# A change to a kernel

A Trainium2 kernel in Tile. Each change is traced through the code before it is run; then its result is given, and at the end why.

## The inputs

From the reference program:

~~~python
D_MODEL = 1024
BATCH = 1
SEQ = 1024
DEPTH = 1
DEC_BATCH = 8
DEC_SEQ = 4
PAST_LEN = 4096
PAGE_SIZE = 128
N_HEADS = 8
KV_HEADS = 2
GROUP = N_HEADS // KV_HEADS
HEAD_DIM = 64
Q_W = N_HEADS * HEAD_DIM
KV_W = KV_HEADS * HEAD_DIM
WINDOW = 128
REL_BUCKETS = 32
REL_MAX_DIST = 128
D_RNN = D_MODEL
RNN_BLOCKS = 16
RNN_BS = D_RNN // RNN_BLOCKS
CONV_W = 4
RG_C = 8.0
D_FF = 4 * D_MODEL
PLE_DIM = 256
EPS = 1e-6
NEG_INF = -1e30
IN_SIZES = (Q_W, KV_W, KV_W, D_RNN, D_RNN, D_MODEL, D_MODEL)
IN_COLS = sum(IN_SIZES)
IN_SPLITS = [int(s) for s in np.cumsum(IN_SIZES)[:-1]]
kernel_name = "hybrid_swa_sink_rglru_decode_step"
~~~

The reference program's inputs, by name, type and shape:

~~~text
x_prompt: float32 [1, 1024, 1024]
x_sample: float32 [8, 4, 1024]
cache_k_win: float32 [1, 8, 128, 2, 64]
cache_v_win: float32 [1, 8, 128, 2, 64]
state_conv: float32 [1, 8, 3, 1024]
state_h: float32 [1, 8, 1024]
p_prompt: float32 [1, 1, 1024, 256]
p_sample: float32 [1, 8, 4, 256]
rel_bias: float32 [32, 8]
norm1_g: float32 [1, 1024]
w_in: float32 [1, 1024, 4864]
q_norm_g: float32 [1, 64]
k_norm_g: float32 [1, 64]
sinks: float32 [1, 8]
w_o_attn: float32 [1, 512, 1024]
conv_w: float32 [1, 4, 1024]
conv_b: float32 [1, 1024]
rg_wa: float32 [1, 16, 64, 64]
rg_ba: float32 [1, 1024]
rg_wx: float32 [1, 16, 64, 64]
rg_bx: float32 [1, 1024]
rg_lambda: float32 [1, 1024]
w_o_rnn: float32 [1, 1024, 1024]
w_out: float32 [1, 1024, 1024]
norm2_g: float32 [1, 1024]
w_up: float32 [1, 1024, 4096]
w_down: float32 [1, 4096, 1024]
ple_norm_g: float32 [1, 1024]
w_ple_gate: float32 [1, 1024, 1024]
w_ple: float32 [1, 256, 1024]
~~~

## The kernel

This version passes the check below. Parts that the changes do not touch are left out, as marked.

~~~python
import heapq
import math
from collections import deque
from contextlib import ExitStack
import numpy as np
import concourse.bass as bass
import concourse.tile as tile
from concourse import mybir
from concourse._compat import with_exitstack
F32 = mybir.dt.float32
F32R = mybir.dt.float32r
AF = mybir.ActivationFunctionType
ALU = mybir.AluOpType
P = 128
D = 1024
KT = D // P
NP = 1024
NB, NT = 8, 4
NS = NB * NT
T = NP + NS
CW = T // 3
CH = [(c * CW, CW) for c in range(3)]
H, G, HD, WIN = 8, 2, 64, 128
QW, KVW = 512, 128
FF = 4096
PLE = 256
EPS = 1e-6
NEG = -1e30
UL = 384
OFF_K, OFF_V = QW, QW + KVW
OFF_XR = QW + 2 * KVW
OFF_GR, OFF_GA, OFF_GRL = OFF_XR + D, OFF_XR + 2 * D, OFF_XR + 3 * D
# ... lines 33 to 45 left out
def sample_mask():
    return np.where(np.arange(P)[:, None] // 16 == np.arange(NS)[None, :] // NT, 0.0, NEG).astype(np.float32)
class Flow:
    def __init__(self):
        self.now, self.count, self.queue = 0, 0, []
    def later(self, chunks, fn):
        heapq.heappush(self.queue, (self.now + chunks, self.count, fn))
        self.count += 1
    def run(self, steps, chunks=0):
        def resume():
            wait = next(steps, None)
            if wait is not None:
                self.later(wait, resume)
        self.later(chunks, resume)
    def step(self):
        self.now += 1
        while self.queue and self.queue[0][0] <= self.now:
            heapq.heappop(self.queue)[2]()
    def finish(self):
        while self.queue:
            self.step()
@with_exitstack
def trunk(ctx: ExitStack, tc: tile.TileContext, I, O):
    nc = tc.nc
    PE, ACT, DVE, POOL, SP = nc.tensor, nc.scalar, nc.vector, nc.gpsimd, nc.sync
    def f32(ap):
        return ap.bitcast(F32)
    ctx.enter_context(tc.manual_schedule())
    flow = Flow()
    pool = lambda name, bufs=1, **kw: ctx.enter_context(tc.tile_pool(name=name, bufs=bufs, **kw))
# ... lines 76 to 78 left out
    big = pool("big")
    early = tc.tile_pool(name="early", bufs=1)
# ... lines 81 to 84 left out
    def main_bank():
        return pm.tile([P, 512], F32, tag="m", name="m")
    def bank():
        return po.tile([P, 512], F32, tag="o", name="o")
    def chunk_tmp(tag, dt=F32, bufs=2):
        return late.tile([P, CW], dt, tag=tag, name=tag, bufs=bufs)
    coming, raws, ready = deque(), deque(), deque()
    def fetch():
        if coming:
            load, split = coming.popleft()
            raws.append((load(), split))
    def divide():
        if raws:
            raw, split = raws.popleft()
            ready.append(split(raw))
            fetch()
    def weights():
        divide()
        return ready.popleft()
    def split_w(raw, nk, low=DVE):
        hi = wpool.tile([P, KT, P], F32R, tag="wh", name="wh")
        lo = wpool.tile([P, KT, P], F32R, tag="wl", name="wl")
        ACT.copy(hi[:, :nk, :], raw[:, :nk, :])
        low.tensor_tensor(lo[:, :nk, :], raw[:, :nk, :], f32(hi[:, :nk, :]), op=ALU.subtract)
        return hi, lo
    def raw_tile():
        return wpool.tile([P, KT, P], F32, tag="wraw", name="wraw")
    def use_w(w, c0, nk=KT, r0=0, low=DVE):
        def load():
            raw = raw_tile()
            SP.dma_start(raw[:, :nk, :], w[r0:r0 + nk * P, c0:c0 + P].rearrange("(k p) c -> p k c", p=P))
            return raw
        coming.append((load, lambda raw: split_w(raw, nk, low)))
    def use_w_q(w, j):
        def load():
            raw = raw_tile()
            for g in range(G):
                c0 = (4 * g + j) * HD
                SP.dma_start(raw[:, :, g * HD:(g + 1) * HD], w[:, c0:c0 + HD].rearrange("(k p) c -> p k c", p=P))
            return raw
        coming.append((load, lambda raw: split_w(raw, KT)))
    def use_w_att(w, c0):
        def load():
            raw = raw_tile()
            for g in range(G):
                SP.dma_start(raw[g * HD:(g + 1) * HD, :4, :],
                             w[g * 256:(g + 1) * 256, c0:c0 + P].rearrange("(k p) c -> p k c", p=HD))
            return raw
        coming.append((load, lambda raw: split_w(raw, 4)))
    def use_w_rg(j):
        def load():
            raw = raw_tile()
            wr = raw[:, :2, :]
            POOL.memset(wr, 0.0)
            for i, name in enumerate(("rg_wa", "rg_wx")):
                for b in range(2):
                    o = slice(b * HD, (b + 1) * HD)
                    SP.dma_start(wr[o, i, o], I[name][0, 2 * j + b])
            return wr
        def split(wr):
            rg = big.tile([P, 4, P], F32R, tag="d5", name="rg")
            ACT.copy(rg[:, 0:2, :], wr)
            DVE.tensor_tensor(rg[:, 2:4, :], wr, f32(rg[:, 0:2, :]), op=ALU.subtract)
            return rg[:, 0:2, :], rg[:, 2:4, :]
        coming.append((load, split))
    def use_w_ple(j):
        def load():
            raw = raw_tile()[:, :2, :]
            SP.dma_start(raw, I["w_ple"][0, :, j * P:(j + 1) * P].rearrange("(k p) c -> p k c", p=P))
            return raw
        def split(raw):
            w = big.tile([P, 4, P], F32R, tag=("e7", "e0")[j % 2], name="wple")
            ACT.copy(w[:, 0:2, :], raw)
            DVE.tensor_tensor(w[:, 2:4, :], raw, f32(w[:, 0:2, :]), op=ALU.subtract)
            return w[:, 0:2, :], w[:, 2:4, :]
        coming.append((load, split))
    w_in = I["w_in"][0]
    GA_ORDER = (5, 0, 6, 4, 1, 2, 3, 7)
    use_w(w_in, OFF_K, low=POOL)
    use_w(w_in, OFF_V)
    for j in range(4):
# ... lines 166 to 184 left out
    for j in range(KT):
        gate, ple = lambda j=j: use_w(I["w_ple_gate"][0], j * P), lambda j=j: use_w_ple(j)
        for use in (gate, ple) if j < KT - 1 else (ple, gate):
            use()
    def product(ps, wk, xk, nk):
        for k in range(nk):
            wh, wl = wk(k)
            xh, xl = xk(k)
            PE.matmul(ps, wh, xh, start=k == 0, stop=False)
            PE.matmul(ps, wh, xl, start=False, stop=False)
            PE.matmul(ps, wl, xh, start=False, stop=k == nk - 1)
    def piece(w, xk, nk, c, epilogue, banks=main_bank):
        wh, wl = w
        t0, n = CH[c]
        ps = banks()[:, :n]
        product(ps, lambda k: (wh[:, k, :], wl[:, k, :]),
                lambda k: tuple(a[:, t0:t0 + n] for a in xk(k)), nk)
        epilogue(c, t0, n, ps)
    def linear(xk, nk, epilogue):
        w = weights()
        for c in range(3):
            piece(w, xk, nk, c, epilogue)
            flow.step()
    def rsqrt(r, ms, u):
        ACT.activation(r, ms, AF.Ln)
        ACT.activation(r, r, AF.Exp, scale=-0.5)
        newton(r, ms, u)
    def newton(r, ms, u):
        DVE.tensor_tensor(u, r, ms, op=ALU.mult)
        DVE.tensor_tensor(u, u, r, op=ALU.mult)
        DVE.scalar_tensor_tensor(r, u, 3.0, r, op0=ALU.subtract, op1=ALU.mult)
    ACT.preload_act_table_set("natural_log_exp_and_others")
    ident = const.tile([P, P], F32, name="ident")
    blk = const1.tile([P, P], F32R, name="blk")
    POOL.memset(f32(blk), 0.0)
    for g in range(G):
        POOL.memset(f32(blk[g * HD:(g + 1) * HD, g * HD:(g + 1) * HD]), 1.0)
    eps = const.tile([P, 1], F32, name="eps")
    POOL.memset(eps, EPS)
    xa = big.tile([P, KT, T], F32R, tag="a", name="xa")
    xb = big.tile([P, KT, T], F32R, tag="b", name="xb")
    g1 = big.tile([P, T], F32, tag="e5", name="g1")
    xp, xs = I["x_prompt"][0], I["x_sample"].rearrange("b t d -> (b t) d")
    tiles = [(t * P, P) for t in range(8)] + [(NP, NS)]
    def rows(prompt, sample, t0, n):
        return prompt[t0:t0 + n] if t0 < NP else sample
    cx = [big.tile([P, 4, T], F32, tag=f"c{i}", name=f"cx{i}") for i in range(2)]
    xin = [cx[1][:, t, :D] for t in range(4)]
    xin += [big.tile([P, T], F32, tag=f"e{t}", name="xt")[:, :D] for t in range(3)]
# ... lines 234 to 237 left out
    def load_x(t):
        t0, n = tiles[t]
        SP.dma_start(xin[t][:n], rows(xp, xs, t0, n))
    sums, root, tmp = (const1.tile([P, 9], F32, name=n) for n in ("sums", "root", "tmp"))
    POOL.memset(sums, 1.0)
    by_pool = (2, 3, 4, 6, 7)
    def squared(t):
        n = tiles[t][1]
        xt = xin[t][:n]
        ACT.activation(squares[:n], xt, AF.Square, accum_out=sums[:n, t:t + 1])
        if t in by_pool:
            POOL.tensor_tensor(xns[t][:n], xt, g1[:n, :D], op=ALU.mult)
    def roots(a, b):
        ms, r, u = (v[:, a:b] for v in (sums, root, tmp))
        DVE.tensor_scalar(ms, ms, 1.0 / D, EPS, op0=ALU.mult, op1=ALU.add)
        rsqrt(r, ms, u)
        DVE.tensor_scalar(r, r, -0.5, None, op0=ALU.mult)
    def scaled(t):
        n = tiles[t][1]
        xt, r = xns[t][:n], root[:n, t:t + 1]
        if t in by_pool:
            DVE.tensor_scalar(xt, xt, r, None, op0=ALU.mult)
        else:
            DVE.scalar_tensor_tensor(xt, xt, r, g1[:n, :D], op0=ALU.mult, op1=ALU.mult)
    def turned(t):
        t0, n = tiles[t]
        xn = xns[t]
        for h in range(2):
            ps = main_bank() if t == 1 else bank()
            pv = ps.rearrange("p (k t) -> p k t", k=4)[:, :, :n]
            for k in range(4):
                kk = 4 * h + k
                PE.transpose(pv[:, k, :], xn[:n, kk * P:(kk + 1) * P], ident[:n, :n])
            ACT.copy(xa[:, 4 * h:4 * h + 4, t0:t0 + n], pv)
            DVE.tensor_tensor(xb[:, 4 * h:4 * h + 4, t0:t0 + n], pv, f32(xa[:, 4 * h:4 * h + 4, t0:t0 + n]), op=ALU.subtract)
    def xnk(k):
        return xa[:, k, :], xb[:, k, :]
    def col(name, j, n=1):
        return vec[:, vec_at[name] + j:vec_at[name] + j + n]
    hg = const.tile([P, 2], F32, name="hg")
    qg, kg = hg[:, 0:1], hg[:, 1:2]
    sink = const.tile([P, H], F32, name="sink")
    vec = const.tile([P, 80], F32, name="vec")
    vec_at = {"g2": 0, "g3": 8, "cw": 16, "cb": 48, "ba": 56, "bx": 64, "lam": 72}
    def load_vectors():
        SP.dma_start(sink, I["sinks"][0].partition_broadcast(P))
        SP.dma_start(smask, I["c_smask"])
        vrow = const1.tile([P, P], F32, name="vrow")
        for key, name in (("g2", "norm2_g"), ("g3", "ple_norm_g"), ("cw", "conv_w"), ("cb", "conv_b"),
                          ("ba", "rg_ba"), ("bx", "rg_bx"), ("lam", "rg_lambda")):
            src = I[name][0]
            src = src.rearrange("w (j p) -> (w j) p", p=P) if key == "cw" else src.rearrange("(j p) -> j p", p=P)
            SP.dma_start(vrow[vec_at[key]:vec_at[key] + src.shape[0], :], src)
        yield 4
        ps = bank()
        PE.transpose(ps[:, :80], vrow[:80, :], ident[:80, :80])
        DVE.tensor_copy(vec, ps[:, :80])
    qh = big.tile([P, 4, T], F32R, tag="c0", name="qh")
    ql = big.tile([P, 4, T], F32R, tag="c1", name="ql")
    kh = [big.tile([P, T], F32R, tag=f"d{g}", name=f"kh{g}") for g in range(G)]
    kl = [big.tile([P, T], F32R, tag=f"d{2 + g}", name=f"kl{g}") for g in range(G)]
    for g in range(G):
        o = slice((1 - g) * HD, (2 - g) * HD)
        POOL.memset(f32(kh[g][o, :]), 0.0)
        POOL.memset(f32(kl[g][o, :]), 0.0)
    knew = const1.tile([P, NS], F32, name="knew")
    qnew = const1.tile([P, 4, NS], F32, name="qnew")
    vnew = const1.tile([NS, P], F32, name="vnew")
    def project_normalised(tag, gain, dest):
        raw = big.tile([P, T], F32, tag=tag, name="raw")
        def epilogue(c, t0, n, ps):
            i = project_normalised.count
            project_normalised.count += 1
            f = big.tile([P, 3, CW], F32, tag=("d6", "d7", "e4", "e5")[i % 2 if i < 4 else (i - 2) % 4], name="hn")
            parts = big.tile([P, 2, CW], F32R, tag=SQUARE_TAGS[i], name="parts")
            x, hi, lo = raw[:, t0:t0 + n], parts[:, 0, :n], parts[:, 1, :n]
            sq, ms, r = (f[:, k, :n] for k in range(3))
            ACT.copy(x, ps)
            ACT.activation(hi, x, AF.Square)
            POOL.tensor_tensor(sq, x, x, op=ALU.mult)
            POOL.tensor_tensor(lo, sq, f32(hi), op=ALU.subtract)
            def rest():
                b = bank()[:, :n]
                PE.matmul(b, blk, hi, start=True, stop=False)
                PE.matmul(b, blk, lo, start=False, stop=True)
                DVE.tensor_scalar(ms, b, 1.0 / HD, EPS, op0=ALU.mult, op1=ALU.add)
                ACT.activation(r, ms, AF.Ln)
                ACT.activation(r, r, AF.Exp, scale=-0.5)
                yield 1
                newton(r, ms, sq)
                DVE.scalar_tensor_tensor(x, x, gain, r, op0=ALU.mult, op1=ALU.mult)
                yield 1
                dest(c, t0, n, x)
            flow.run(rest(), 2)
        return epilogue
    project_normalised.count = 0
    SQUARE_TAGS = ("e3", "e7", "e3") + ("e0", "e1") * 4 + ("e0", "e7", "e2", "e7")
    def put_k(c, t0, n, kn):
        for g in range(G):
            o = slice(g * HD, (g + 1) * HD)
            ACT.copy(kh[g][o, t0:t0 + n], kn[o])
            DVE.tensor_tensor(kl[g][o, t0:t0 + n], kn[o], f32(kh[g][o, t0:t0 + n]), op=ALU.subtract)
        if c == 2:
            DVE.tensor_copy(knew, kn[:, n - NS:])
            flow.later(2, lambda: window_out(kn[:, n - NS - WIN:n - NS], knew, "k"))
    def window_out(last, new, which):
        ps = bank()
        PE.transpose(ps[:, :P], last, ident)
        PE.transpose(ps[:NS, P:2 * P], new, ident)
        w = const1.tile([P, 2, P], F32, tag="win", name="win", bufs=2)
        DVE.tensor_copy(w[:, 0, :], ps[:, :P])
        DVE.tensor_copy(w[:NS, 1, :], ps[:NS, P:2 * P])
        SP.dma_start(O[f"{which}_win_prompt"].rearrange("a b w g d -> (a b w) (g d)"), w[:, 0, :])
        out = O[f"{which}_win_sample"][0].rearrange("s w g d -> s w (g d)")
        SP.dma_start(out[:, WIN - NT:, :], w[:NS, 1, :])
        SP.dma_start(out[:, :WIN - NT, :], I[f"cache_{which}_win"][0, :, NT:].rearrange("s w g d -> s w (g d)"))
        if which == "v":
            DVE.tensor_copy(vnew, w[:NS, 1, :])
    s_dram = spill.tile([KT, P, T], F32, name="s_dram")
    def gate_r(j):
        st = stream.tile([P, T], F32, tag="st", name="sgr")
        linear(xnk, KT,
               lambda c, t0, n, ps: ACT.copy(st[:, t0:t0 + n], ps))
        SP.dma_start(s_dram[j], st)
    def put_q(j):
        def put(c, t0, n, qn):
            ACT.copy(qh[:, j, t0:t0 + n], qn)
            DVE.tensor_tensor(ql[:, j, t0:t0 + n], qn, f32(qh[:, j, t0:t0 + n]), op=ALU.subtract)
            if c == 2:
                DVE.tensor_copy(qnew[:, j, :], qn[:, n - NS:])
        return put
    relb = const1.tile([64, H], F32, name="relb")
    POOL.memset(relb, 0.0)
    POOL.memset(relb[32:33, :], NEG)
    sel = stream.tile([64, UL], F32, tag="st", name="sel")
    by_dist = big.tile([H, UL], F32, tag="d4", name="by_dist")
    rev = spill.tile([H, P * UL], F32, name="rev")
    NK = WIN + NS
    smask = const1.tile([P, NS], F32, name="smask")
    sb = const1.tile([P, G, NK], F32, name="sb")
    sk = const1.tile([P, G], F32, name="sk")
    bias = []
    def by_distance():
        ps = main_bank()
        PE.matmul(ps[:H, :UL], relb, sel, start=True, stop=True)
        return ps
    def by_distance_out(ps):
        DVE.tensor_copy(by_dist, ps[:H, :UL])
        SP.dma_start(rev.rearrange("h (p u) -> h p u", u=UL), by_dist.unsqueeze(1).to_broadcast([H, P, UL]))
    def biases():
        for g in range(G):
            b = big.tile([P, 4, 2 * WIN], F32, tag=f"e{g}", name=f"bias{g}")
            SP.dma_start(b, rev[4 * g:4 * g + 4, WIN - 1:WIN - 1 + P * (UL - 1)]
                         .rearrange("h (q u) -> q h u", u=UL - 1)[:, :, :2 * WIN])
            bias.append(b)
        few = stream.tile([NT * 4, G, WIN + NT + 1], F32, tag="st", name="few")
        for t in range(NT):
            o = slice(4 * t, 4 * t + 4)
            SP.dma_start(few[o, :, :WIN + NT], rev[:, WIN - 1 - t:2 * WIN - 1 - t + NT].rearrange("(g h) k -> h g k", g=G))
            SP.dma_start(few[o, :, WIN + NT:], I["sinks"][0].rearrange("(g h o) -> h g o", g=G, o=1))
        each = stream.tile([NT * 4, NB, NT * 4], F32, tag="st", name="each")
        POOL.tensor_copy(each, ident[:NT * 4, :NT * 4].unsqueeze(1).to_broadcast([NT * 4, NB, NT * 4]))
        yield 2
        ps = bank()[:, :G * (WIN + NT + 1)].rearrange("p (g k) -> p g k", g=G)
        PE.matmul(ps, each, few, start=True, stop=True)
        DVE.tensor_copy(sb[:, :, :WIN], ps[:, :, :WIN])
        DVE.tensor_copy(sk, ps[:, :, WIN + NT])
        for g in range(G):
            DVE.tensor_tensor(sb[:, g, WIN:].rearrange("p (s t) -> p s t", t=NT),
                              smask.rearrange("p (s t) -> p s t", t=NT),
                              ps[:, g, WIN:WIN + NT].unsqueeze(1).to_broadcast([P, NB, NT]), op=ALU.add)
    vt = stream.tile([P, T], F32, tag="st", name="vt")
    load_x(0)
# ... lines 411 to 419 left out
    for g in range(G):
        go = slice(g * HD, (g + 1) * HD)
        SP.dma_start(hg[go, 0:1], I["q_norm_g"][0].rearrange("(p o) -> p o", o=1))
        SP.dma_start(hg[go, 1:2], I["k_norm_g"][0].rearrange("(p o) -> p o", o=1))
    for t in range(4, 9):
        load_x(t)
    put_kraw = project_normalised("e6", kg, put_k)
    put_v = lambda c, t0, n, ps: ACT.copy(vt[:, t0:t0 + n], ps)
    held = []
    hold = lambda *a: held.append(a)
    def release(put):
        put(*held.pop(0))
# ... lines 432 to 447 left out
    turned(3)
    POOL.tensor_scalar(qg, qg, -0.5 * HD ** -0.5, None, op0=ALU.mult)
    POOL.tensor_scalar(kg, kg, -0.5, None, op0=ALU.mult)
    release(put_kraw)
    flow.step()
    piece(w_v, xnk, KT, 0, hold)
    dist = by_distance()
# ... lines 455 to 463 left out
    by_distance_out(dist)
    flow.step()
    piece(w_k, xnk, KT, 1, hold)
    scaled(6)
# ... lines 468 to 470 left out
    release(put_kraw)
    flow.step()
    piece(w_v, xnk, KT, 1, hold)
    turned(7)
    turned(8)
    release(put_v)
    flow.step()
    piece(w_k, xnk, KT, 2, put_kraw)
    divide()
    flow.step()
    piece(w_v, xnk, KT, 2, put_v)
    flow.step()
    vh = big.tile([P, 8, P], F32R, tag="d4", name="vh")
    vl = big.tile([P, 8, P], F32R, tag="d5", name="vl")
    def turn_v():
        for h in range(2):
            ps = bank()
            for t in range(4):
                PE.transpose(ps[:, t * P:(t + 1) * P], vt[:, (4 * h + t) * P:(4 * h + t + 1) * P], ident)
            pv = ps.rearrange("p (t d) -> p t d", t=4)
            ACT.copy(vh[:, 4 * h:4 * h + 4, :], pv)
            DVE.tensor_tensor(vl[:, 4 * h:4 * h + 4, :], pv, f32(vh[:, 4 * h:4 * h + 4, :]), op=ALU.subtract)
            yield 1
        window_out(vt[:, NP - WIN:NP], vt[:, NP:], "v")
    flow.run(turn_v(), 1)
    flow.run(load_vectors(), 0)
    flow.run(biases(), 11)
    for j, tag in enumerate(("e7", "e2", "e3", "e6")):
        linear(xnk, KT, project_normalised(tag, qg, put_q(j)))
    def attend(g):
        hs = slice(4 * g, 4 * g + 4)
        go = slice(g * HD, (g + 1) * HD)
        def logits(b):
            q0 = b * WIN
            k0 = max(0, q0 - WIN)
            nk = q0 + WIN - k0
            m, nm, den, es = (const1.tile([P, 4], F32, tag=f"{n}{g}", name=n, bufs=2) for n in ("mx", "nm", "den", "es"))
            S = big.tile([P, 4, 2 * WIN], F32, tag=f"e{2 + g}", name="S")
            for jp in range(2):
                ps = bank().rearrange("p (j k) -> p j k", j=2)
                for jj in range(2):
                    j = 2 * jp + jj
                    o = ps[:, jj, :nk]
                    PE.matmul(o, qh[:, j, q0:q0 + WIN], kh[g][:, k0:k0 + nk], start=True, stop=False)
                    PE.matmul(o, qh[:, j, q0:q0 + WIN], kl[g][:, k0:k0 + nk], start=False, stop=False)
                    PE.matmul(o, ql[:, j, q0:q0 + WIN], kh[g][:, k0:k0 + nk], start=False, stop=True)
                for jj in range(2):
                    j = 2 * jp + jj
                    o = ps[:, jj, :nk]
                    DVE.tensor_tensor_reduce(S[:, j, :nk], o, bias[g][:, j, 2 * WIN - nk:], 1.0, sink[:, 4 * g + j:4 * g + j + 1],
                                             op0=ALU.add, op1=ALU.max, accum_out=m[:, j:j + 1])
            DVE.tensor_scalar(nm, m, -1.0, None, op0=ALU.mult)
            for j in range(4):
                ACT.activation(S[:, j, :nk], S[:, j, :nk], AF.Exp, bias=nm[:, j:j + 1], accum_out=den[:, j:j + 1])
            DVE.tensor_tensor(es, sink[:, hs], nm, op=ALU.add)
            ACT.activation(es, es, AF.Exp)
            DVE.tensor_tensor(den, den, es, op=ALU.add)
            DVE.reciprocal(den, den)
            POOL.tensor_tensor(S[:, :, :nk], S[:, :, :nk], den.unsqueeze(2).to_broadcast([P, 4, nk]), op=ALU.mult)
            return S
        def turn(b, S):
            ph = big.tile([P, 2, 512], F32R, tag=f"e{4 + 2 * g}", name="ph")
            pl = big.tile([P, 2, 512], F32R, tag=f"e{5 + 2 * g}", name="pl")
            for kb in range(2 if b else 1):
                ps = bank()
                for j in range(4):
                    PE.transpose(ps[:, j * WIN:(j + 1) * WIN], S[:, j, kb * WIN:(kb + 1) * WIN], ident)
                ACT.copy(ph[:, kb, :], ps)
                DVE.tensor_tensor(pl[:, kb, :], ps, f32(ph[:, kb, :]), op=ALU.subtract)
            return ph, pl
        def values(b, ph, pl):
            q0 = b * WIN
            kts = [b - 1, b] if b else [b]
            ps = bank()
            for kb, kt in enumerate(kts):
                PE.matmul(ps, vh[:, kt, :], ph[:, kb, :], start=kb == 0, stop=False)
                PE.matmul(ps, vh[:, kt, :], pl[:, kb, :], start=False, stop=False)
                PE.matmul(ps, vl[:, kt, :], ph[:, kb, :], start=False, stop=kt == b)
            pv = ps[go].rearrange("p (j q) -> p j q", j=4)
            ACT.copy(qh[go, :, q0:q0 + WIN], pv)
            DVE.tensor_tensor(ql[go, :, q0:q0 + WIN], pv, f32(qh[go, :, q0:q0 + WIN]), op=ALU.subtract)
        S = logits(0)
        yield 2
        for b in range(8):
            pp = turn(b, S)
            if b < 7:
                S = logits(b + 1)
            yield 2 if b < 5 else 1
            values(b, *pp)
            if b < 7:
                yield 1
    def attend_samples():
        ck = big.tile([P, NB, P], F32, tag="e7", name="ck")
        cv = big.tile([P, NB, P], F32, tag="e6", name="cv")
        SP.dma_start(ck, I["cache_k_win"][0].rearrange("s w g d -> w s (g d)"))
        SP.dma_start(cv, I["cache_v_win"][0].rearrange("s w g d -> w s (g d)"))
        e4 = big.tile([P, T], F32, tag="e4", name="e4")
        S = e4[:, :G * NK].rearrange("p (g k) -> p g k", g=G)
        qa = [e4[:, 320 + g * P:320 + (g + 1) * P] for g in range(G)]
        ats = [e4[:, o:o + P] for o in (576, 320)]
        pt, ptn = (e4[:, o:o + n].rearrange("p (g k) -> p g k", g=G) for o, n in ((704, 2 * P), (0, 2 * P)))
        qz = []
        for g in range(G):
            go = slice(g * HD, (g + 1) * HD)
            z = big.tile([P, D], F32, tag=f"e{2 + g}", name="qz")
            POOL.memset(z, 0.0)
            POOL.memset(qa[g], 0.0)
            src = qnew[go].rearrange("p j (s t) -> p s t j", t=NT)
            POOL.tensor_copy(qa[g][go].rearrange("p (s t j) -> p s t j", s=NB, t=NT), src)
            step = P + NT * 4
            for s in range(NB):
                POOL.tensor_copy(z[go, s * step:s * step + NT * 4].rearrange("p (t j) -> p t j", t=NT), src[:, s])
            qz.append(z)
        yield 2
        kt = big.tile([P, NB, P], F32, tag="e5", name="kt")
        for h in range(2):
            ps = bank()
            for s in range(4):
                PE.transpose(ps[:, s * P:(s + 1) * P], ck[:, 4 * h + s, :], ident)
            ACT.copy(kt[:, 4 * h:4 * h + 4, :], ps.rearrange("p (s w) -> p s w", s=4))
        yield 1
        m, nm, den, es = (const1.tile([P, G], F32, tag="s" + n, name=n) for n in ("mx", "nm", "den", "es"))
        for g in range(G):
            c = slice(g, g + 1)
            ps = bank()
            for s in range(NB):
                PE.matmul(ps[:, :WIN], qz[g][:, s * P:(s + 1) * P], kt[:, s, :], start=s == 0, stop=s == NB - 1)
            PE.matmul(ps[:, WIN:NK], qa[g], knew, start=True, stop=True)
            DVE.tensor_tensor_reduce(S[:, g, :], ps[:, :NK], sb[:, g, :], 1.0, sk[:, c],
                                     op0=ALU.add, op1=ALU.max, accum_out=m[:, c])
            DVE.tensor_scalar(nm[:, c], m[:, c], -1.0, None, op0=ALU.mult)
            ACT.activation(S[:, g, :], S[:, g, :], AF.Exp, bias=nm[:, c], accum_out=den[:, c])
            ACT.activation(es[:, c], sk[:, c], AF.Exp, bias=nm[:, c])
            DVE.tensor_tensor(den[:, c], den[:, c], es[:, c], op=ALU.add)
            DVE.reciprocal(den[:, c], den[:, c])
            DVE.tensor_scalar(S[:, g, :], S[:, g, :], den[:, c], None, op0=ALU.mult)
            yield 1
        ps = bank()
        for g in range(G):
# ... lines 610 to 612 left out
        DVE.tensor_copy(ptn[:NS], ps[:NS, 2 * P:].rearrange("p (g k) -> p g k", g=G))
        yield 1
        ps = bank()
        PE.matmul(ps[:, :2 * P], vnew, ptn[:NS], start=True, stop=True)
        pv = ps[:, 2 * P:].rearrange("p (g k) -> p g k", g=G)
        for s in range(NB):
            if s == NB // 2:
                yield 1
            PE.matmul(pv[:, :, s * 16:(s + 1) * 16], cv[:, s, :], pt[:, :, s * 16:(s + 1) * 16], start=True, stop=True)
        yield 1
        for g in range(G):
            go = slice(g * HD, (g + 1) * HD)
            at = ats[g]
            DVE.tensor_copy(at[go], ps[go, g * P:(g + 1) * P])
            DVE.tensor_tensor(at[go], at[go], pv[go, g], op=ALU.add)
            av = at[go].rearrange("p (s t j) -> p s t j", s=NB, t=NT)
            hv = qh[go, :, NP:].rearrange("p j (s t) -> p s t j", t=NT)
            lv = ql[go, :, NP:].rearrange("p j (s t) -> p s t j", t=NT)
            for j in range(4):
                ACT.copy(hv[:, :, :, j], av[:, :, :, j])
                DVE.tensor_tensor(lv[:, :, :, j], av[:, :, :, j], f32(hv[:, :, :, j]), op=ALU.subtract)
    lam = col("lam", 0, KT)
    lt = const1.tile([P, 5, KT], F32, name="lt")
    la, ls, lz, lz2, lp = (lt[:, i, :] for i in range(5))
    nc8, nc16, pc8 = (const1.tile([P, KT], F32, name=n) for n in ("nc8", "nc16", "pc8"))
    def decay():
        DVE.tensor_scalar(la, lam, -1.0, None, op0=ALU.mult)
        DVE.tensor_tensor(ls, la, lam, op=ALU.max)
        ACT.activation(ls, ls, AF.Sigmoid, scale=-1.0)
        POOL.tensor_scalar(lz, ls, -1.0, 2.0, op0=ALU.mult, op1=ALU.add)
        yield 1
        DVE.reciprocal(lz, lz)
        POOL.tensor_tensor(lz, lz, ls, op=ALU.mult)
        POOL.tensor_tensor(lz2, lz, lz, op=ALU.mult)
        POOL.tensor_scalar(lp, lz2, 1.0 / 17, 1.0 / 15, op0=ALU.mult, op1=ALU.add)
        for d in (13, 11, 9, 7, 5, 3, 1):
            POOL.tensor_tensor(lp, lp, lz2, op=ALU.mult)
            POOL.tensor_scalar(lp, lp, 1.0 / d, None, op0=ALU.add)
            if d in (11, 5):
                yield 2
        POOL.tensor_tensor(lp, lp, lz, op=ALU.mult)
        DVE.tensor_scalar(la, la, 0.0, 8.0, op0=ALU.max, op1=ALU.mult)
        POOL.tensor_scalar(lp, lp, 16.0, None, op0=ALU.mult)
        POOL.tensor_tensor(pc8, lp, la, op=ALU.add)
        POOL.tensor_scalar(nc8, pc8, -1.0, None, op0=ALU.mult)
        POOL.tensor_scalar(nc16, pc8, -2.0, None, op0=ALU.mult)
    flow.run(decay(), 6)
    srow = stream.tile([P, T], F32, tag="st", name="srow")
    SP.dma_start(srow[:24, :D], I["state_conv"][0].rearrange("s w d -> (s w) d"))
    SP.dma_start(srow[24:32, :D], I["state_h"][0])
    state = const1.tile([P, KT, 36], F32, name="state")
    def turn_state():
        ps = bank()
        for j in range(KT):
            PE.transpose(ps[:, j * 32:(j + 1) * 32], srow[:32, j * P:(j + 1) * P], ident[:32, :32])
        DVE.tensor_copy(state[:, :, :32], ps[:, :KT * 32].rearrange("p (j s) -> p j s", j=KT))
    flow.later(2, turn_state)
    flow.run(attend(0), 3)
    flow.run(attend(1), 4)
    for j in range(KT):
        gate_r(j)
    flow.run(attend_samples(), 4)
    rnn, scans, scan_of = [], deque(), deque()
    def recur(j):
        xr = big.tile([P, T], F32, tag="d6", name="xr")
        xsp = const1.tile([P, NB, 7], F32, tag="xsp", name="xsp", bufs=2)
        POOL.memset(xr[:, 0:3], 0.0)
        def put_xr(c, t0, n, ps):
            if c < 2:
                ACT.copy(xr[:, 3 + t0:3 + t0 + n], ps)
            else:
                ACT.copy(xr[:, 3 + t0:3 + NP], ps[:, :n - NS])
                ACT.copy(xsp[:, :, 3:], ps[:, n - NS:].rearrange("p (s t) -> p s t", t=NT))
        POOL.tensor_copy(xsp[:, :, 0:3], state[:, j, :24].rearrange("p (s w) -> p s w", w=3))
        linear(xnk, KT, put_xr)
        xc = big.tile([P, T], F32, tag="d0", name="xc")
        xcs = xc[:, NP:].rearrange("p (s t) -> p s t", t=NT)
        cw = lambda i: col("cw", i * KT + j)
        ACT.activation(xc[:, :NP], xr[:, 3:3 + NP], AF.Identity, scale=cw(3), bias=col("cb", j))
        ACT.activation(xcs, xsp[:, :, 3:7], AF.Identity, scale=cw(3), bias=col("cb", j))
        for i in range(3):
            DVE.scalar_tensor_tensor(xc[:, :NP], xr[:, i:i + NP], cw(i), xc[:, :NP], op0=ALU.mult, op1=ALU.add)
            DVE.scalar_tensor_tensor(xcs, xsp[:, :, i:i + NT], cw(i), xcs, op0=ALU.mult, op1=ALU.add)
        POOL.tensor_copy(state[:, j, 32:35], xr[:, NP:NP + 3])
        POOL.tensor_copy(state[:, j, 0:24].rearrange("p (s w) -> p s w", w=3), xsp[:, :, 4:7])
        gl = big.tile([P, T], F32, tag=f"e{j}", name="gl")
        def gates():
            xh = big.tile([P, T], F32R, tag="d1", name="xch")
            xl = big.tile([P, T], F32R, tag="d2", name="xcl")
            ACT.copy(xh, xc)
            DVE.tensor_tensor(xl, xc, f32(xh), op=ALU.subtract)
            divide()
            yield 1
            wh, wl = ready.popleft()
            rt = big.tile([P, T], F32, tag="d3", name="rt")
            it = big.tile([P, T], F32, tag="d4", name="it")
            for i, (dst, bname) in enumerate(((rt, "ba"), (it, "bx"))):
                for c, (t0, n) in enumerate(CH):
                    b = bank()[:, :n]
                    product(b, lambda k: (wh[:, i, :], wl[:, i, :]), lambda k: (xh[:, t0:t0 + n], xl[:, t0:t0 + n]), 1)
                    ACT.activation(dst[:, t0:t0 + n], b, AF.Sigmoid, bias=col(bname, j))
                if i == 0:
                    yield 1
            a = big.tile([P, T], F32, tag="d7", name="a")
            a2 = big.tile([P, T], F32, tag="d1", name="a2")
            th = big.tile([P, T], F32, tag="d2", name="th")
# ... lines 719 to 721 left out
            POOL.tensor_tensor(it, it, xc, op=ALU.mult)
            yield 1
            DVE.scalar_tensor_tensor(th, a2, 1.0, th, op0=ALU.add, op1=ALU.mult)
            scans.append((a, th, it))
        def scan():
# ... lines 727 to 731 left out
            ah = const1.tile([P, NB], F32, tag="ah", name="ah")
            DVE.tensor_tensor(ah, a0, state[:, j, 24:32], op=ALU.mult)
            DVE.tensor_tensor(b0, b0, ah, op=ALU.add)
            DVE.memset(a0, 0.0)
            hh = big.tile([P, T], F32, tag="d4", name="hh")
            DVE.tensor_tensor_scan(hh, a, th, 0.0, op0=ALU.mult, op1=ALU.add)
            POOL.tensor_copy(state[:, j, 35:36], hh[:, NP - 1:NP])
            POOL.tensor_copy(state[:, j, 24:32], hh[:, NP:].rearrange("p (s t) -> p s t", t=NT)[:, :, NT - 1])
# ... lines 740 to 743 left out
        scan_of.append(scan)
        flow.run(gates(), 2)
        linear(xnk, KT,
               lambda c, t0, n, ps: ACT.activation(gl[:, t0:t0 + n], ps, AF.Gelu_apprx_tanh))
    for j in range(KT):
        recur(j)
    flow.later(3, lambda: scan_of.popleft()())
    A = [None] * KT
    for j in GA_ORDER:
        A[j] = big.tile([P, T], F32, tag=f"d{j}", name="A")
        linear(xnk, KT,
               lambda c, t0, n, ps: ACT.activation(A[j][:, t0:t0 + n], ps, AF.Sigmoid))
    ra = big.tile([P, KT, T], F32R, tag="a", name="ra")
    rb_ = big.tile([P, KT, T], F32R, tag="b", name="rb_")
    for j in range(KT):
        linear(lambda k: (qh[:, k, :], ql[:, k, :]), 4,
               lambda c, t0, n, ps: DVE.tensor_tensor(A[j][:, t0:t0 + n], A[j][:, t0:t0 + n], ps, op=ALU.mult))
        ACT.copy(ra[:, j, :], rnn[j])
        DVE.tensor_tensor(rb_[:, j, :], rnn[j], f32(ra[:, j, :]), op=ALU.subtract)
    def last_rows():
        crow = stream.tile([P, T], F32, tag="st", name="crow")
        for h in range(2):
            ps = bank()
            for j in range(4):
                PE.transpose(ps[:36, j * P:(j + 1) * P], state[:, 4 * h + j, :], ident)
            DVE.tensor_copy(crow[:36, h * 512:(h + 1) * 512], ps[:36, :])
        SP.dma_start(O["conv_prompt"][0, 0], crow[32:35, :D])
        SP.dma_start(O["conv_sample"][0].rearrange("s w d -> (s w) d"), crow[0:24, :D])
        SP.dma_start(O["h_prompt"][0], crow[35:36, :D])
        SP.dma_start(O["h_sample"][0], crow[24:32, :D])
    last_rows()
    early.__exit__(None, None, None)
    late = pool("late")
    ones = late.tile([P, P], F32, name="ones")
    POOL.memset(ones, 1.0)
    X = [None] * KT
    def residual(j):
        X[j] = big.tile([P, T], F32, tag=f"d{j}", name="X")
        xi = stream.tile([P, 8, P], F32, tag="st", name="xi")
        xj = late.tile([NS, P], F32, tag="xj", name="xj")
        SP.dma_start(xi, xp[:, j * P:(j + 1) * P].rearrange("(t p) d -> p t d", p=P))
        SP.dma_start(xj, xs[:, j * P:(j + 1) * P])
        yield 2
        for h in range(2):
            ps = bank()
            for t in range(4):
                PE.transpose(ps[:, t * P:(t + 1) * P], xi[:, 4 * h + t, :], ident)
            ACT.copy(X[j][:, h * 512:(h + 1) * 512], ps)
        ps = bank()
        PE.transpose(ps[:, :NS], xj, ident[:NS, :NS])
        ACT.copy(X[j][:, NP:], ps[:, :NS])
    mh = [big.tile([P, 4, T], F32R, tag=f"c{i}", name=f"mh{i}") for i in range(2)]
    ml = [None] * KT
    for j in range(KT):
        st = stream.tile([P, T], F32, tag="st", name="sin")
        SP.dma_start(st, s_dram[j])
        ACT.activation(st, st, AF.Sigmoid)
        ml[j] = big.tile([P, T], F32R, tag=f"e{j}", name="ml")
        def put_mix(c, t0, n, ps):
            o = slice(t0, t0 + n)
            DVE.tensor_tensor(st[:, o], st[:, o], ps, op=ALU.mult)
            POOL.tensor_tensor(st[:, o], st[:, o], A[j][:, o], op=ALU.add)
            hi = mh[j // 4][:, j % 4, o]
            ACT.copy(hi, st[:, o])
            DVE.tensor_tensor(ml[j][:, o], st[:, o], f32(hi), op=ALU.subtract)
        if j == KT - 1:
            first = residual(0)
# ... lines 811 to 813 left out
    x1a = big.tile([P, KT, T], F32R, tag="a", name="x1a")
    x1b = big.tile([P, KT, T], F32R, tag="b", name="x1b")
    ssq = late.tile([P, T], F32, name="ssq")
    def with_gain(j, gname, xh, xl, o, ssq):
        sq = chunk_tmp("t")
        n = o.stop - o.start
        x = X[j][:, o]
        if j == 0:
            POOL.tensor_tensor(ssq[:, o], x, x, op=ALU.mult)
        else:
            POOL.tensor_tensor(sq[:, :n], x, x, op=ALU.mult)
            POOL.tensor_tensor(ssq[:, o], ssq[:, o], sq[:, :n], op=ALU.add)
        g = col(gname, j)
        ACT.activation(xh[:, j, o], x, AF.Identity, scale=g)
        DVE.scalar_tensor_tensor(xl[:, j, o], x, g, f32(xh[:, j, o]), op0=ALU.mult, op1=ALU.subtract)
    def mean_square(ssq):
        for t0, n in CH:
            b = bank()[:, :n]
            PE.matmul(b, ones, ssq[:, t0:t0 + n], start=True, stop=True)
            DVE.tensor_scalar(ssq[:, t0:t0 + n], b, 1.0 / D, EPS, op0=ALU.mult, op1=ALU.add)
# ... lines 834 to 836 left out
        def put_x1(c, t0, n, ps):
            o = slice(t0, t0 + n)
            DVE.tensor_tensor(X[j][:, o], X[j][:, o], ps, op=ALU.add)
            with_gain(j, "g2", x1a, x1b, o, ssq)
# ... lines 841 to 843 left out
    NF = FF // P // 8
    x2a = x2b = None
    for f in range(NF):
        uh = [big.tile([P, 4, T], F32R, tag=f"c{i}", name=f"uh{i}") for i in range(2)]
        ul = [None] * 8
        for i in range(8):
            ul[i] = big.tile([P, T], F32R, tag=f"e{i}", name="ul")
            def put_up(c, t0, n, ps):
                o = slice(t0, t0 + n)
                st = stream.tile([P, 2, CW], F32, tag="st", name="rl")
                hi = uh[i // 4][:, i % 4, o]
                ACT.activation(st[:, 0, :n], ps, AF.Relu)
                POOL.tensor_tensor(st[:, 1, :n], st[:, 0, :n], st[:, 0, :n], op=ALU.mult)
                ACT.activation(hi, st[:, 0, :n], AF.Square)
                DVE.tensor_tensor(ul[i][:, o], st[:, 1, :n], f32(hi), op=ALU.subtract)
# ... lines 859 to 864 left out
        if f == NF - 1:
            ssq2 = stream.tile([P, T], F32, tag="st", name="ssq2")
            x2a = big.tile([P, KT, T], F32R, tag="a", name="x2a")
            x2b = big.tile([P, KT, T], F32R, tag="b", name="x2b")
        for j in range(KT):
            def put_down(c, t0, n, ps):
                o = slice(t0, t0 + n)
                DVE.tensor_tensor(X[j][:, o], X[j][:, o], ps, op=ALU.add)
                if f == NF - 1:
                    DVE.tensor_tensor(X[j][:, o], X[j][:, o], rms[:, o], op=ALU.mult)
                    with_gain(j, "g3", x2a, x2b, o, ssq2)
            linear(lambda k: (uh[k // 4][:, k % 4, :], ul[k]), KT, put_down)
    def norm3():
        mean_square(ssq2)
        ACT.preload_act_table_set("natural_log_exp_and_others")
        for t0, n in CH:
            o = slice(t0, t0 + n)
            rsqrt(rms[:, o], ssq2[:, o], chunk_tmp("t")[:, :n])
    flow.later(1, norm3)
    ph = big.tile([P, 2, T], F32R, tag="c0", name="pph")
    pl = big.tile([P, 2, T], F32R, tag="c1", name="ppl")
    pp, psm = I["p_prompt"][0, 0], I["p_sample"][0].rearrange("b t d -> (b t) d")
    def embedding():
        pis = [big.tile([P, 4, PLE], F32, tag=f"e{h}", name="pi") for h in range(2)]
        ps_ = big.tile([NS, PLE], F32, tag="e2", name="pis")
# ... lines 890 to 893 left out
        def split(o, ks, ps):
            ACT.copy(ph[:, ks, o], ps)
            DVE.tensor_tensor(pl[:, ks, o], ps, f32(ph[:, ks, o]), op=ALU.subtract)
        ps = bank()
# ... lines 898 to 912 left out
    def write_out(j, parts):
        for tt in parts:
            yo = big.tile([P, len(tt), P], F32, tag=f"e{next(yo_tags)}", name="yo")
            ps = bank()
            n = NS if tt[0] == 8 else P
            for i, t in enumerate(tt):
                PE.transpose(ps[:n, i * P:(i + 1) * P], X[j][:, t * P:t * P + n], ident)
            ACT.copy(yo[:n], ps[:n, :len(tt) * P].rearrange("p (t d) -> p t d", t=len(tt)))
            dst = rows(yp, ys, tt[0] * P, len(tt) * P)[:, j * P:(j + 1) * P]
            SP.dma_start(dst.rearrange("(t p) d -> p t d", p=n), yo[:n])
            yield 1
    yo_tags = iter(([5, 6, 1, 2] * KT)[:3 * (KT - 1)] + [6, 7, 3, 1, 2])
    for j in range(KT):
        gt = big.tile([P, T], F32, tag=f"e{3 + j % 2}", name="gt")
        last = j == KT - 1
        def put_gate(c, t0, n, ps):
            o = slice(t0, t0 + n)
            DVE.tensor_tensor(gt[:, o], ps, rms[:, o], op=ALU.mult)
            ACT.activation(gt[:, o], gt[:, o], AF.Sigmoid, scale=-0.5)
        def put_y(c, t0, n, ps):
            o = slice(t0, t0 + n)
            DVE.tensor_tensor(gt[:, o], gt[:, o], ps, op=ALU.mult)
            DVE.tensor_tensor(X[j][:, o], X[j][:, o], gt[:, o], op=ALU.add)
        def embedded(put):
            w = ready.popleft()
            for c in range(3):
                piece(w, lambda k: (ph[:, k, :], pl[:, k, :]), 2, c, put, banks=bank)
        held, first = [], []
        if last:
            embedded(lambda *a: first.append(a))
        def put_last(c, t0, n, ps):
            parts = [slice(i * n // (c or 1), (i + 1) * n // (c or 1)) for i in range(c or 1)]
            for put, src in ((put_gate, ps), (put_y, first[c][3])):
                for p in parts:
                    put(c, t0 + p.start, p.stop - p.start, src[:, p])
# ... lines 948 to 962 left out
_INS = ["x_prompt", "x_sample", "cache_k_win", "cache_v_win", "state_conv", "state_h", "p_prompt", "p_sample",
# ... lines 964 to 966 left out
_OUTS = [("y_prompt", (1, 1024, 1024)), ("y_sample", (8, 4, 1024)),
# ... lines 968 to 971 left out
def kernel(**inputs):
# ... lines 973 to 981 left out
    arrays, I, O = {}, {}, {}
    for name, a in given.items():
        arrays[f"in_{name}"] = a
        I[name] = nc.dram_tensor(f"in_{name}", a.shape, mybir.dt.from_np(a.dtype), kind="ExternalInput").ap()
    for name, shape in _OUTS:
        O[name] = nc.dram_tensor(f"out_{name}", shape, F32, kind="ExternalOutput").ap()
# ... lines 988 to 992 left out
~~~

## The check

Each version is built for the chip and then run in the instruction-level simulator with its race detector on. The run must end, and the outputs must be finite and agree with the reference within bounds. A version can fail by a data race, a semaphore race, a deadlock, NaN or inf, wrong values, a read of memory that it has not written, or a refusal by the build. The simulator fills memory that was never written with NaN and refuses most reads of bytes that still belong to an earlier tile. Tile gives a tile its slot at its first write; tiles of one tag take their slots in the order in which the code first writes them, while other ready work may be reordered; a deadlock over slots is found when the kernel is built.

## Change 1, to the kernel above

~~~diff
--- before.py
+++ after.py
@@ -296,10 +296,6 @@
     ql = big.tile([P, 4, T], F32R, tag="c1", name="ql")
     kh = [big.tile([P, T], F32R, tag=f"d{g}", name=f"kh{g}") for g in range(G)]
     kl = [big.tile([P, T], F32R, tag=f"d{2 + g}", name=f"kl{g}") for g in range(G)]
-    for g in range(G):
-        o = slice((1 - g) * HD, (2 - g) * HD)
-        POOL.memset(f32(kh[g][o, :]), 0.0)
-        POOL.memset(f32(kl[g][o, :]), 0.0)
     knew = const1.tile([P, NS], F32, name="knew")
     qnew = const1.tile([P, 4, NS], F32, name="qnew")
     vnew = const1.tile([NS, P], F32, name="vnew")
@@ -332,11 +328,16 @@
         return epilogue
     project_normalised.count = 0
     SQUARE_TAGS = ("e3", "e7", "e3") + ("e0", "e1") * 4 + ("e0", "e7", "e2", "e7")
+    def halves(g):
+        return slice(g * HD, (g + 1) * HD), slice((1 - g) * HD, (2 - g) * HD)
     def put_k(c, t0, n, kn):
         for g in range(G):
-            o = slice(g * HD, (g + 1) * HD)
-            ACT.copy(kh[g][o, t0:t0 + n], kn[o])
-            DVE.tensor_tensor(kl[g][o, t0:t0 + n], kn[o], f32(kh[g][o, t0:t0 + n]), op=ALU.subtract)
+            o, other = halves(g)
+            hi, lo = kh[g][:, t0:t0 + n], kl[g][:, t0:t0 + n]
+            ACT.copy(hi[o], kn[o])
+            ACT.copy(hi[other], kn[o])
+            DVE.tensor_tensor(lo[o], kn[o], f32(hi[o]), op=ALU.subtract)
+            POOL.tensor_tensor(lo[other], kn[o], f32(hi[o]), op=ALU.subtract)
         if c == 2:
             DVE.tensor_copy(knew, kn[:, n - NS:])
             flow.later(2, lambda: window_out(kn[:, n - NS - WIN:n - NS], knew, "k"))
@@ -361,8 +362,11 @@
         SP.dma_start(s_dram[j], st)
     def put_q(j):
         def put(c, t0, n, qn):
-            ACT.copy(qh[:, j, t0:t0 + n], qn)
-            DVE.tensor_tensor(ql[:, j, t0:t0 + n], qn, f32(qh[:, j, t0:t0 + n]), op=ALU.subtract)
+            for g, low in enumerate((DVE, POOL)):
+                o, other = halves(g)
+                both = (qh, ql)[g][:, j, t0:t0 + n]
+                ACT.copy(both[o], qn[o])
+                low.tensor_tensor(both[other], qn[o], f32(both[o]), op=ALU.subtract)
             if c == 2:
                 DVE.tensor_copy(qnew[:, j, :], qn[:, n - NS:])
         return put
@@ -480,16 +484,18 @@
     flow.step()
     piece(w_v, xnk, KT, 2, put_v)
     flow.step()
-    vh = big.tile([P, 8, P], F32R, tag="d4", name="vh")
-    vl = big.tile([P, 8, P], F32R, tag="d5", name="vl")
+    vs = [big.tile([P, 8, P], F32R, tag=f"d{4 + g}", name="vs") for g in range(G)]
     def turn_v():
         for h in range(2):
             ps = bank()
             for t in range(4):
                 PE.transpose(ps[:, t * P:(t + 1) * P], vt[:, (4 * h + t) * P:(4 * h + t + 1) * P], ident)
             pv = ps.rearrange("p (t d) -> p t d", t=4)
-            ACT.copy(vh[:, 4 * h:4 * h + 4, :], pv)
-            DVE.tensor_tensor(vl[:, 4 * h:4 * h + 4, :], pv, f32(vh[:, 4 * h:4 * h + 4, :]), op=ALU.subtract)
+            for g in range(G):
+                o, other = halves(g)
+                v = vs[g][:, 4 * h:4 * h + 4, :]
+                ACT.copy(v[:, :, o], pv[:, :, o])
+                DVE.tensor_tensor(v[:, :, other], pv[:, :, o], f32(v[:, :, o]), op=ALU.subtract)
             yield 1
         window_out(vt[:, NP - WIN:NP], vt[:, NP:], "v")
     flow.run(turn_v(), 1)
@@ -497,27 +503,25 @@
     flow.run(biases(), 11)
     for j, tag in enumerate(("e7", "e2", "e3", "e6")):
         linear(xnk, KT, project_normalised(tag, qg, put_q(j)))
-    def attend(g):
-        hs = slice(4 * g, 4 * g + 4)
-        go = slice(g * HD, (g + 1) * HD)
-        def logits(b):
+    def attend():
+        def logits(g, b):
             q0 = b * WIN
             k0 = max(0, q0 - WIN)
             nk = q0 + WIN - k0
+            hs = slice(4 * g, 4 * g + 4)
             m, nm, den, es = (const1.tile([P, 4], F32, tag=f"{n}{g}", name=n, bufs=2) for n in ("mx", "nm", "den", "es"))
             S = big.tile([P, 4, 2 * WIN], F32, tag=f"e{2 + g}", name="S")
             for jp in range(2):
                 ps = bank().rearrange("p (j k) -> p j k", j=2)
                 for jj in range(2):
                     j = 2 * jp + jj
-                    o = ps[:, jj, :nk]
-                    PE.matmul(o, qh[:, j, q0:q0 + WIN], kh[g][:, k0:k0 + nk], start=True, stop=False)
-                    PE.matmul(o, qh[:, j, q0:q0 + WIN], kl[g][:, k0:k0 + nk], start=False, stop=False)
-                    PE.matmul(o, ql[:, j, q0:q0 + WIN], kh[g][:, k0:k0 + nk], start=False, stop=True)
+                    q = (qh, ql)[g][:, j, q0:q0 + WIN]
+                    PE.matmul(ps[:, jj, :nk], q, kh[g][:, k0:k0 + nk], start=True, stop=False)
+                    PE.matmul(ps[:, jj, :nk], q, kl[g][:, k0:k0 + nk], start=False, stop=True)
                 for jj in range(2):
                     j = 2 * jp + jj
-                    o = ps[:, jj, :nk]
-                    DVE.tensor_tensor_reduce(S[:, j, :nk], o, bias[g][:, j, 2 * WIN - nk:], 1.0, sink[:, 4 * g + j:4 * g + j + 1],
+                    DVE.tensor_tensor_reduce(S[:, j, :nk], ps[:, jj, :nk], bias[g][:, j, 2 * WIN - nk:], 1.0,
+                                             sink[:, 4 * g + j:4 * g + j + 1],
                                              op0=ALU.add, op1=ALU.max, accum_out=m[:, j:j + 1])
             DVE.tensor_scalar(nm, m, -1.0, None, op0=ALU.mult)
             for j in range(4):
@@ -528,7 +532,7 @@
             DVE.reciprocal(den, den)
             POOL.tensor_tensor(S[:, :, :nk], S[:, :, :nk], den.unsqueeze(2).to_broadcast([P, 4, nk]), op=ALU.mult)
             return S
-        def turn(b, S):
+        def turn(g, b, S):
             ph = big.tile([P, 2, 512], F32R, tag=f"e{4 + 2 * g}", name="ph")
             pl = big.tile([P, 2, 512], F32R, tag=f"e{5 + 2 * g}", name="pl")
             for kb in range(2 if b else 1):
@@ -538,25 +542,36 @@
                 ACT.copy(ph[:, kb, :], ps)
                 DVE.tensor_tensor(pl[:, kb, :], ps, f32(ph[:, kb, :]), op=ALU.subtract)
             return ph, pl
-        def values(b, ph, pl):
-            q0 = b * WIN
+        def values(g, b, parts):
+            o, other = halves(g)
             kts = [b - 1, b] if b else [b]
             ps = bank()
             for kb, kt in enumerate(kts):
-                PE.matmul(ps, vh[:, kt, :], ph[:, kb, :], start=kb == 0, stop=False)
-                PE.matmul(ps, vh[:, kt, :], pl[:, kb, :], start=False, stop=False)
-                PE.matmul(ps, vl[:, kt, :], ph[:, kb, :], start=False, stop=kt == b)
-            pv = ps[go].rearrange("p (j q) -> p j q", j=4)
-            ACT.copy(qh[go, :, q0:q0 + WIN], pv)
-            DVE.tensor_tensor(ql[go, :, q0:q0 + WIN], pv, f32(qh[go, :, q0:q0 + WIN]), op=ALU.subtract)
-        S = logits(0)
-        yield 2
+                for part in parts:
+                    PE.matmul(ps, vs[g][:, kt, :], part[:, kb, :], start=kb == 0 and part is parts[0],
+                              stop=kt == b and part is parts[1])
+            ACT.copy(sums[o], ps[other])
+            DVE.tensor_tensor(sums[o], sums[o], ps[o], op=ALU.add)
+        def keep(b):
+            q = slice(b * WIN, (b + 1) * WIN)
+            v = sums.rearrange("p (j q) -> p j q", j=4)
+            ACT.copy(qh[:, :, q], v)
+            DVE.tensor_tensor(ql[:, :, q], v, f32(qh[:, :, q]), op=ALU.subtract)
+        sums = big.tile([P, 4 * WIN], F32, tag="d6", name="sums")
+        S = [None] * G
+        for g in range(G):
+            S[g] = logits(g, 0)
+            yield 1
         for b in range(8):
-            pp = turn(b, S)
-            if b < 7:
-                S = logits(b + 1)
-            yield 2 if b < 5 else 1
-            values(b, *pp)
+            parts = [None] * G
+            for g in range(G):
+                parts[g] = turn(g, b, S[g])
+                if b < 7:
+                    S[g] = logits(g, b + 1)
+                yield 1
+            for g in range(G):
+                values(g, b, parts[g])
+            keep(b)
             if b < 7:
                 yield 1
     def attend_samples():
@@ -667,8 +682,7 @@
             PE.transpose(ps[:, j * 32:(j + 1) * 32], srow[:32, j * P:(j + 1) * P], ident[:32, :32])
         DVE.tensor_copy(state[:, :, :32], ps[:, :KT * 32].rearrange("p (j s) -> p j s", j=KT))
     flow.later(2, turn_state)
-    flow.run(attend(0), 3)
-    flow.run(attend(1), 4)
+    flow.run(attend(), 2)
     for j in range(KT):
         gate_r(j)
     flow.run(attend_samples(), 4)
~~~

### Trace

1. The hunks, in diff order.
   - The POOL memsets that zeroed the unused halves of `kh[g]`, `kl[g]` (tags d0 to d3) go.
   - `put_k` writes both halves of `kh[g]`, `kl[g]`, some writes crossing from partitions `o` to `other`.
   - `put_q` makes `qh` the group-0 tile and `ql` the group-1 tile, each with high and low halves.
   - `vh`, `vl` become `vs[0]`, `vs[1]`, on the same tags d4 and d5.
   - `attend()` handles both groups: two matmuls per logit, new `values`, new `keep`, and a new tile `sums` [128, 512] F32 on tag d6.
   - One `flow.run(attend(), 2)` replaces the runs at 3 and 4.

2. Memsets removed: is every byte of `kh[g]` written? The chunks start at 0, 352 and 704, each 352 wide, giving 1056 = T. `hi[o]`, `hi[other]`, `lo[o]` and `lo[other]` cover partitions 0..127. Both `lo` writes read `hi[o]`, written just before them. No NaN remains.

3. Product algebra. For g=0, `qh[0:64]` = hi(q) and `qh[64:128]` = q − hi(q). `kh[0]` holds hi(k) in both halves and `kl[0]` the remainder in both. The two matmuls sum hi·hi + lo·hi + hi·lo + lo·lo. For g=1 the halves of `ql` are swapped and the same sum results. The logits are right.

4. Operands. `lo[other]` on POOL reads `kn[o]` and `hi[o]`, both SBUF, both starting in one quadrant, and writes at the other half. `kn` and `qn` are slices of `raw`, not PSUM, so POOL touches no PSUM. The Vector rule about two SBUF inputs in different quadrants is not met. Does POOL accept an output starting 64 partitions away from its input? The Trainium skill's GPSIMD page describes each core as owning 16 partitions for ordinary compute, but states no refusal of a shifted output. This stays a residual risk, not a finding.

5. Values. The columns of `vs[g]` are hi(v) at `o` and the remainder at `other`, so `ps[o]` = hi(v)·p and `ps[other]` = lo(v)·p. The start flag is set only for kb=0 with `parts[0]`; stop only for kt=b with `parts[1]`. For b=0 that is 2 matmuls, for b=3 or b=7 it is 4, one group each. `ACT.copy(sums[o], ps[other])` then adding `ps[o]` gives the full sum, with one PSUM input in the add.

6. `keep(b)` overwrites columns of block b in both `qh` and `ql`. Are the queries of block b still needed? `logits(0, b)` and `logits(1, b)` come before it, as does block b+1, which has other columns. The output is again plain hi in `qh` and lo in `ql`, as the later `linear` over four k tiles wants. `attend_samples` writes columns NP onward for both `go` halves and takes its queries from `qnew`. The values hold.

7. Flow times, with S = `flow.now` at the start of the q loop. Twelve steps bring it to S+12. Chunk i=14 (last of q) is issued at S+11. Its `rest` runs at S+13, `newton` at S+14, and `put_q` at S+15. Chunk i=12 (j=3, c=0) is issued at S+9 and reaches `put_q` at S+13. The new `attend` is due at S+14 and `logits(0, 0)` reads columns 0..127 of all j, written by then. `biases` starts at S+11, so `bias` is filled.

8. Attend by hand. S+14: `logits(0,0)`. S+15: `logits(1,0)`. For block b, g=0 turns at S+16+3b, g=1 at S+17+3b, and `values` with `keep` run at S+18+3b. b=0: 16, 17, 18. b=3: 25, 26, 27. b=6: 34, 35, 36. b=7: 37, 38, 39.

9. Older users of the tags. Is e6 free for `turn(1,0)` at S+17? `raw` of j=3 is last read at S+15. Tags e4 and e5 end with `newton` at S+12 and S+13, before S+16. Tag e7 (`parts`, i=14) ends at S+13. Tag e2 (`parts`, i=13) is read at S+12, before S is written at S+14. Tag d6 has `hn` for i=14, since (14−2)%4 = 0, last used at S+14; `sums` is first written at S+18. These close.

10. Later users of the tags. `attend_samples` starts at S+36+4 = S+40, after the last use of e6 and e7 at S+39. `gates` starts at S+39+2 = S+41 and takes d4 then, after `values` at S+39. The weight order for d5 is in left-out lines and is not guessed at.

11. Who takes d6 after `sums`? The eight `gate_r` calls give 24 steps, S+12 to S+36. Then `recur(0)` runs `xr = big.tile([P, T], F32, tag="d6", name="xr")` and at once `POOL.memset(xr[:, 0:3], 0.0)`, with now = S+36. At that point `keep(6)` is done but block 7 is not: `turn(0,7)` comes at S+37, `turn(1,7)` at S+38, `values` and `keep(7)` at S+39, all inside `recur(0)`'s `linear`. `sums` is one tile over all blocks, created before the loop, and `big` has one slot per tag.

12. Can the wait resolve? `xr` gets d6 only after the last read of `sums`, in `keep(7)`. The first piece's epilogue at S+36 puts `ACT.copy(xr[:, 3 + t0:3 + t0 + n], ps)` on ACT. Later on ACT, from S+37 on, stand `ACT.copy(ph[:, kb, :], ps)` of `turn(0,7)`, `ACT.copy(sums[o], ps[other])` and the copy in `keep(7)`. The copy to `xr` waits for d6, d6 waits for `keep(7)`, and `keep(7)` waits behind that copy on in-order ACT. The kernel is built under `tc.manual_schedule()`, so the written order is what stands. This is a cycle.

13. Did the old code have it? The old `attend(g)` held nothing on d6 and its last blocks used e and d4/d5 tags, so `xr` found d6 free from S+14. The tile `sums` is what adds the conflict.

14. Weighing. Arithmetic, coverage and the other tags close. The d6 overlap is fixed by the step counts, and is met while slots are assigned, before any simulated run. Only a scheduler that moves block 7's work ahead of the blocked `xr` writes would escape it; the shifted POOL outputs are a smaller doubt. The forecast is a slot deadlock between `sums` and `xr`.

Verdict before the run: it deadlocks (chance of passing: 10 in 100).

### Result

The version deadlocked.

~~~text
DeadlockException: Deadlock detected!
Tile xr_2749 (needed by I-2751, InstMemset from kernel.py::693) is waiting for a slot of tag 'd6' of pool 'big' (bufs=1); all of that tag's slots are held by sums_1292.
Tile wraw_2901 (needed by I-2902, InstDMACopy from kernel.py::115) is waiting for a slot of tag 'wraw' (without tag= or offset=, a tile's tag is its name) of pool 'weights' (bufs=2); all of that tag's slots are held by wraw_2558, wraw_2757.
If the tiles on a line above must be live at the same time, raise bufs= for their tag or give some of them another tag.
  line 1002, in kernel: with _tile.TileContext(nc) as tc:
~~~

## Trying a fix

Steps 11 and 12 found this fault: `xr_2749`, first written by the memset I-2751, waits for the one d6 slot that `sums_1292` holds until `keep(7)`. The separate `wraw_2901` line, for I-2902, is likely the backlog of that stall.

~~~diff
--- before.py
+++ after.py
@@ -558,5 +558,5 @@
             ACT.copy(qh[:, :, q], v)
             DVE.tensor_tensor(ql[:, :, q], v, f32(qh[:, :, q]), op=ALU.subtract)
-        sums = big.tile([P, 4 * WIN], F32, tag="d6", name="sums")
+        sums = big.tile([P, 4 * WIN], F32, tag="d7", name="sums")
         S = [None] * G
         for g in range(G):
~~~

Tag d7 is last used by `hn` of i=11, whose `newton` is at S+11; `sums` holds it from S+18 to S+39. Its next printed user, `a` in `gates`, comes at S+43, so the cycle closes without more space. The build had assigned slots up to `xr`, so earlier conflicts look unlikely. Remaining doubts are left-out users of d7, the d5 weight order and the simulated run, including POOL's shifted outputs. Chance of passing: 84 in 100.

The patched version passed the check.

The run confirms that no slot deadlock is left and that the outputs agree with the reference; the patched version was not run on a chip. The patch cures the fault: `sums` and `xr` no longer share a slot, the only orders added are those of the slot of d7, where `a` now waits for the last use of `sums`, and the whole change stays. It gives up nothing printed. That no left-out line needs d7 between S+18 and S+39 is borne out only by this run.

## Why change 1 failed

With one slot to a tag, a new tile's first write waits for the last use of the tile before it. If the written order puts work that this last use depends on, in some engine's queue, behind that write or behind what waits for it, the build cannot finish. This follows from how slots are given at the first write, under `tc.manual_schedule()`. Before the change, `attend(g)` kept its data on tags that `xr` did not share.

On a chip. The build stops while the instructions are being ordered, so no program exists and nothing reaches a chip.

The trace in hindsight. Step 11 decided it with its count of flow steps, and step 12 supplies the path through ACT, which the message does not print.

Step 10 is false in "takes d4 then": at S+41 `gates` writes d1 and d2, and `it` takes d4 at its first write, after two yields, at S+43. The margin over S+39 remains.

Step 10 leaves d5 open because of left-out lines, and step 4 leaves open the POOL outputs shifted by 64 partitions. The patched version keeps both, so its run settles them for the check.

To carry over. When a change adds a tile that lives across the yields of a delayed generator under a manual schedule, count in flow steps its last use and the next first write on its tag. With one slot, that write must not be issued before the last use if the work that leads to that use would stand, in some engine's queue, behind the write or behind what waits for it.
